# A change to a kernel

A Trainium2 kernel in raw Bass. Each change is traced through the code before it is run; then its result is given, and at the end why.

## The inputs

From the reference program:

~~~python
D_MODEL = 1024
BATCH = 1
SEQ = 512
DEPTH = 2
RW_HEADS = 8
RW_HEAD_DIM = 64
RW_WIDTH = RW_HEADS * RW_HEAD_DIM
RW_DECAY_RANK = 64
RW_ICLR_RANK = 64
RW_GATE_RANK = 128
RW_COLS = 3 * RW_WIDTH + RW_DECAY_RANK + RW_ICLR_RANK + RW_GATE_RANK
RW_GN_EPS = 64e-5
RET_HEADS = 4
RET_QK_DIM = 64
RET_V_DIM = 128
RET_QK_WIDTH = RET_HEADS * RET_QK_DIM
RET_V_WIDTH = RET_HEADS * RET_V_DIM
RET_COLS = 2 * RET_QK_WIDTH + 2 * RET_V_WIDTH
RET_CHUNK = 128
ROPE_BASE = 10000.0
SG_GROUPS = 4
SG_CHUNK = 128
SG_WIDTH = 512
SG_GROUP_DIM = SG_WIDTH // SG_GROUPS
SG_COLS = 2 * SG_WIDTH
N_BRANCH = 3
BRANCH_WIDTH = 512
GATE_COLS = N_BRANCH * D_MODEL
IN_COLS = RW_COLS + RET_COLS + SG_COLS + GATE_COLS
D_FF = 2816
CONV_WIDTH = 3
EPS = 1e-6
N_HEADS = 4
HEAD_DIM = 64
BR_WIDTH = N_HEADS * HEAD_DIM
N_BRANCH_2 = 5
N_MEM = 256
ROPE_THETA = 10000.0
Q_BLOCK = 128
DSA_TOPK_MAX = 256
IDX_HEADS = 4
IDX_DIM = 32
KV_LATENT = 128
NSA_KV_DIM = 64
CMP_LEN = 32
CMP_STRIDE = 16
def setup_inputs(seed=0):
    out = dict(first_inputs(seed))
    for name, value in second_inputs(seed + 1).items():
        if name != "x":
            out[name + "_2"] = value
    return out
def setup_inputs(seed=0):
    import zlib
    import numpy as np
    out = dict(_drawn_inputs(seed))
    spreads = {}
    factors = {'rw_w_up': 8.0,
     'rw_a0': 4.8,
     'rw_k_k': 4.971,
     'rw_k_a': 4.233,
     'rw_lnx_g': 4.426,
     'rw_lnx_b': 8.0,
     'sg_ln_g': 5.07,
     'sg_ln_b': 8.0,
     'ffn_conv_b': 3.88,
     'norm_g_2': 3.821,
     'kv_norm_2': 8.0,
     'nsa_pe_k_2': 8.0,
     'nsa_pe_v_2': 3.962,
     'nsa_wc1_k_2': 2.726,
     'nsa_wc2_k_2': 2.73,
     'mem_norm_2': 8.0,
     'final_norm_2': 2.788}
    for name, (base, spread) in spreads.items():
        noise = np.random.default_rng([zlib.crc32(name.encode()), seed]).standard_normal(out[name].shape)
        drawn = base * np.exp(spread * noise) if base else spread * noise
        out[name] = jnp.asarray(drawn.astype(out[name].dtype))
    for name, factor in factors.items():
        out[name] = (out[name] * factor).astype(out[name].dtype)
    return out
~~~

## The kernel

This version passes the check below. Parts that the changes do not touch are left out, as marked.

~~~python
from contextlib import ExitStack, contextmanager
import numpy as np
import concourse.bass as bass
import concourse.mybir as mybir
F32 = mybir.dt.float32
F32R = mybir.dt.float32r
I32 = mybir.dt.int32
ALU = mybir.AluOpType
ACT = mybir.ActivationFunctionType
AX = mybir.AxisListType
P = 128
T = 512
D = 1024
KD = D // P
DEPTH = 2
CH = 128
NCH = T // CH
RING = 4
# ... lines 19 to 98 left out
    def settle(self):
        self.engine.wait_ge(self.sem, self.n)
# ... lines 101 to 105 left out
        self.stack, self.used, self.count = ExitStack(), [], 0
# ... lines 107 to 109 left out
    stack, side = ExitStack(), "ab"[ENDED.count % 2]
    ENDED.count += 1
    sems = {name: stack.enter_context(nc.semaphore(f"{name}_{side}")) for name in names if not (landed and name in LANDED)}
# ... lines 113 to 119 left out
    ENDED.stack, ENDED.used = stack, list(sems.values())
LANDED = [f"landed{s}" for s in range(RING)]
def slot(core, s, width):
    return core.slots[:, s * width:(s + 1) * width]
def load_ahead(sp, sems, core, split, unit, blocks, landed):
    sp.wait_ge(sems["split"], split)
    for n in range(RING):
        sp.dma_start(slot(core, n, blocks * P), unit(n)).then_inc(landed[n], 16)
def stream(sp, sems, core, unit, count, blocks=KD, ring=RING, freed="split", ahead=False):
# ... lines 129 to 147 left out
                      core.wh[:, half, 0:width].bitcast(F32), ALU.subtract).then_inc(sems["split"], 1)
# ... lines 149 to 166 left out
    dve.tensor_tensor(core.wl[:, 0, at], raw[:, at], core.wh[:, 0, at].bitcast(F32), ALU.subtract).then_inc(sems["split"], 1)
# ... lines 168 to 171 left out
        pe.wait_ge(sems["split"], 1)
def three_passes(pe, bank, core, half, h_ready=None, firsts=None):
# ... lines 174 to 184 left out
def project(pe, sems, core, count, h_ready=None):
    def tile(s, split, evacuated, h_ready=None):
        if h_ready is None:
            pe.wait_ge(sems["split"], split)
# ... lines 189 to 229 left out
def spread_root(pe, sems, core, first=0, bank=7):
# ... lines 231 to 235 left out
def opening_round(act, sems, core, gain, high):
    for k in range(KD):
        act.mul(high[:, k, :], core.x[:, k, :], gain[:, k:k + 1]).then_inc(sems["u_rounded"], 1)
        if k == 0:
            act.wait_ge(sems[LANDED[0]], 16)
            first_high(act, sems, core, slot(core, 0, KD * P))
        if k == 1:
            other_high(act, sems, core, slot(core, 0, KD * P))
# ... lines 244 to 248 left out
def opening_split(dve, sems, core, gain, high, low):
    for k in range(KD):
# ... lines 251 to 253 left out
        if k == 0:
            first_low(dve, sems, core, slot(core, 0, KD * P))
        if k == 1:
            other_low(dve, sems, core, slot(core, 0, KD * P))
# ... lines 258 to 260 left out
def norm_scale(dve, sems, own, x, root, gain, out, tiles=KD):
# ... lines 262 to 268 left out
def norm_raw(dve, sems, core, gain, tmp, k):
# ... lines 270 to 273 left out
def norm_high(act, sems, core, tmp, k):
    act.wait_ge(sems["raw"], k + 1)
    act.copy(core.hh[:, k, :], tmp[:, k % 4, :]).then_inc(sems["h_rounded"], 1)
def norm_low(dve, sems, core, tmp, k):
# ... lines 278 to 287 left out
def fill_table():
    slots = [(("tail", n), KD) for n in range(3)]
# ... lines 290 to 304 left out
def rwkv(nc, core, layer, b, units, loads, y, landed, first_gates):
    par, small, con, banks = core.par, core.small, core.con, core.banks
# ... lines 307 to 311 left out
    kk, grow, tmp = core.x[:, 0:4, :], core.x[:, 4:8, :], y
# ... lines 313 to 355 left out
    u_high, u_low = b["u_high"], b["u_low"]
    gain, norm_tmp = par[:, PAR1["norm1"]:PAR1["norm1"] + 8], b["norm_tmp"]
    with phase(nc, *LANDED, "projected", "evacuated", "scaled", "mixed", "rounded", "split", *NORM, *OPENING, "params", "x_spilled",
# ... lines 359 to 361 left out
               "own", "own_act", landed=landed) as (block, sems):
        @block.sync
        def _(sp):
            def load(s):
                tile = RW_ORDER[s] if s < RW_TILES else s
                sp.dma_start(slot(core, s % RING, KD * P), units(tile)).then_inc(sems[LANDED[s % RING]], 16)
            def spill(s):
                if RW_TILES <= s < count:
                    sp.wait_ge(sems["evacuated"], s + 1)
                    landed = core.last_spill if s == count - 1 else sems[f"spilled{s % 2}"]
                    sp.dma_start(core.p_spill[s - RW_TILES], staging[:, s % 2, :]).then_inc(landed, 16)
# ... lines 373 to 375 left out
            for s in range(RING, count):
                sp.wait_ge(sems["split"], s - RING + 1)
                load(s)
                spill(s - 6)
            sp.wait_ge(sems["split"], count - 2)
            sp.dma_start(early_gate(core, 0), first_gates(0)).then_inc(core.early[0], 16)
# ... lines 382 to 384 left out
            sp.dma_start(early_gate(core, 1), first_gates(1)).then_inc(core.early[1], 16)
# ... lines 386 to 391 left out
        def _(pe):
            def tile_block(s, kb):
                if s == 0:
                    await_first(pe, sems, kb)
                elif kb == 0:
                    pe.wait_ge(sems["split"], s + 1)
# ... lines 398 to 427 left out
            for s in range(RW_TILES):
                for kb in range(KD):
                    tile_block(s, kb)
                if s == 3:
                    pe.wait_ge(sems["params"], 16 * len(loads))
# ... lines 433 to 462 left out
            def pairs(g, left, n):
# ... lines 464 to 502 left out
            def recur(piece):
# ... lines 504 to 509 left out
                first, second = banks[6], banks[7]
# ... lines 511 to 616 left out
        def _(act):
            own = Own(act, sems["own_act"])
            opening_round(act, sems, core, gain, u_high)
# ... lines 620 to 689 left out
            def steps(name):
# ... lines 691 to 740 left out
        def _(dve):
            own = Own(dve, sems["own"])
            opening_split(dve, sems, core, gain, u_high, u_low)
# ... lines 744 to 751 left out
            for s in range(RW_TILES):
# ... lines 753 to 757 left out
                if s < 4:
                    norm_raw(dve, sems, core, gain, norm_tmp, 2 * s)
                    norm_raw(dve, sems, core, gain, norm_tmp, 2 * s + 1)
# ... lines 761 to 767 left out
                if s == 5:
                    dve.wait_ge(sems["params"], 16 * len(loads))
# ... lines 770 to 917 left out
class Extra:
    def __init__(self, unit, first, count, slots, banks, staging, early=()):
        self.unit, self.first, self.count, self.banks, self.staging = unit, first, count, banks, staging
        self.early, self.skip = early, len(early)
        self.blocks, self.done = slots_of(slots, count)
# ... lines 923 to 925 left out
    def raw(self, core, t):
        return self.early[t][0] if t < self.skip else slot(core, (t - self.skip) % RING, KD * P)
def extra_load(sp, sems, core, e, t):
    sp.dma_start(e.raw(core, t), e.unit(e.first + t)).then_inc(sems[LANDED[(t - e.skip) % RING]], 16)
def extra_first_loads(sp, sems, core, e):
    for t in range(e.skip, e.skip + RING):
# ... lines 932 to 937 stand in the diff
    def spill(t):
        if t >= 0:
            sp.wait_ge(sems["evacuated"], t + 1)
            sp.dma_start(core.g_spill[e.first + t], e.staging[t % 2]).then_inc(sems[SPILLED[t % 2]], 16)
    if not begun:
        extra_first_loads(sp, sems, core, e)
    for t in range(e.skip + RING, e.count):
        sp.wait_ge(sems["split"], t - RING + 1)
# ... lines 946 to 951 left out
def extra_products(pe, sems, core, e, name):
    for n in range(e.pe_at, min(e.pe_at + e.blocks[name], KD * e.count)):
        t, k = divmod(n, KD)
        if k == 0:
            pe.wait_ge(sems["split"], t + 1)
            if t >= len(e.banks):
                pe.wait_ge(sems["evacuated"], t - len(e.banks) + 1)
        mm = block_passes(pe, e.bank(t)[:, :], core, t % 2, k, core.hh[:, k, :], core.hl[:, k, :], k == 0, k == KD - 1)
        if k == KD - 1:
            mm.then_inc(sems["projected"], 1)
    e.pe_at += e.blocks[name]
def extra_high(act, sems, core, e, t):
    if t < e.count:
        if t < e.skip:
            act.wait_ge(e.early[t][1], e.early[t][2])
        else:
            act.wait_ge(sems[LANDED[(t - e.skip) % RING]], 16 * (1 + (t - e.skip) // RING))
        if t >= 2:
            act.wait_ge(sems["projected"], t - 1)
        act.copy(core.wh[:, t % 2, 0:KD * P], e.raw(core, t)).then_inc(sems["rounded"], 1)
# ... lines 972 to 979 left out
def extra_highs(act, sems, core, e, name):
    while e.high_at < e.done.get(name, 0):
        extra_high(act, sems, core, e, e.high_at + 2)
        e.high_at += 1
def extra_low(dve, sems, core, e, t):
    if t < e.count:
        dve.wait_ge(sems["rounded"], t + 1)
        dve.tensor_tensor(core.wl[:, t % 2, 0:KD * P], e.raw(core, t), core.wh[:, t % 2, 0:KD * P].bitcast(F32), ALU.subtract)\
            .then_inc(sems["split"], 1)
# ... lines 989 to 992 left out
def branches(nc, core, b, y_rw, y, y_sg, e, first_gates):
    con, banks, ident, par, small = core.con_b, core.banks, core.ident, core.par, core.small_b
    p_rs, tmp, root, ws = b["p_rs"], b["tmp"], b["root"], b["ws"]
# ... lines 996 to 1006 left out
    with phase(nc, *EXTRA, "tables", "qk_landed", "v_landed", "sv_landed", "su_landed", "g_landed", "small_landed", "mean_mm",
# ... lines 1008 to 1034 left out
        def _(pe):
            def fill(n):
                extra_products(pe, sems, core, e, n)
# ... lines 1038 to 1118 left out
            for h in range(4):
                pe.matmul(banks[sum_banks[h]][:, :], core.ones[:, :], tmp[:, h, :], start=True, stop=True).then_inc(sems["summed"], 1)
# ... lines 1121 to 1130 left out
        def _(act):
# ... lines 1132 to 1135 left out
            extra_high(act, sems, core, e, 0)
            extra_high(act, sems, core, e, 1)
# ... lines 1138 to 1187 left out
        def _(dve):
            own = Own(dve, sems["own"])
# ... lines 1190 to 1202 left out
            def norm_pair(m):
# ... lines 1204 to 1209 left out
                dve.tensor_tensor(y_rw[:, m, :], tmp[:, m, :], b["D"][:, m, :], ALU.mult).then_inc(sems["rw_done"], 1)
            def square_and_gate(c):
                t = slice(c * CH, (c + 1) * CH)
                dve.wait_ge(sems["y_out"], 2 * (c + 1))
                dve.tensor_tensor(tmp[:, :, t], y[:, :, t], y[:, :, t], ALU.mult).then_inc(sems["squared"], 1)
# ... lines 1215 to 1218 left out
            for m in range(4):
# ... lines 1220 to 1223 left out
                dve.tensor_tensor(root[:, m, :], tmp[:, m, :], tmp[:, m, :], ALU.mult).then_inc(sems["centred"], 1)
# ... lines 1225 to 1245 left out
            causal = con[:, CONST1B["incl_su"]:CONST1B["incl_su"] + P].rearrange("p (o t) -> p o t", o=1).to_broadcast([P, 4, P])
# ... lines 1247 to 1292 left out
def merge(nc, core, layer, gates, branch, out_units, ys, highs, lows, blocks, merged, gate, part, following, stored, reload, loads=()):
    n_br = len(ys)
    kept = stored.shape[2]
    own = n_br - kept
    per = own + 1
    count = KD * per
    banks, x = core.banks, core.x
# ... lines 1300 to 1303 left out
    with nc.sbuf_tensor(f"squares{core.count}", [P, 3, T], F32) as core.squares, \
            phase(nc, *LANDED, "stored0", "stored1", "reloaded", "loaded", "gate_mm", "branch_mm", "rounded", "split", "gated", "opened",
                  "taken", "added", "y_rounded", "y_split", "m_rounded", "m_split", "projected", "x_added", *ROOT, *FIRSTS,
                  landed=core.landed[2]) as (block, sems):
# ... lines 1308 to 1315 left out
        def _(sp):
# ... lines 1317 to 1331 left out
            for n in range(RING, count + KD):
                sp.wait_ge(sems["split"], n - RING + 1)
# ... lines 1334 to 1339 left out
            if loads:
                sp.wait_ge(sems["loaded"], 16 * len(loads))
# ... lines 1342 to 1344 left out
        def _(pe):
            for n in range(count):
                d, i = divmod(n, per)
                if n:
                    pe.wait_ge(sems["split"], n + 1)
# ... lines 1350 to 1365 left out
            for d in range(KD):
                n = count + d
                pe.wait_ge(sems["split"], n + 1)
# ... lines 1369 to 1418 left out
        def _(dve):
            def low(n):
                if n < count + KD:
                    dve.wait_ge(sems["rounded"], n + 1)
                    dve.tensor_tensor(core.wl[:, n % 2, 0:width(n)], place(n), core.wh[:, n % 2, 0:width(n)].bitcast(F32),
                                      ALU.subtract).then_inc(sems["split"], 1)
# ... lines 1425 to 1471 left out
def ffn(nc, core, up_units, down_units, conv, high, low, landed, following, loads, rope=None, final=None):
    par, banks, x = core.par, core.banks, core.x
    count, down_w = 2 * FFN_TILES, DOWN * P
    total = count + len(DOWN_ORDER)
    gain = par[:, PAR1["norm2"]:PAR1["norm2"] + 8]
    core.count += 1
    with nc.sbuf_tensor(f"squares{core.count}", [P, 3, T], F32) as core.squares, \
            phase(nc, *LANDED, "projected", "evacuated", "scaled", "rounded", "split", *OPENING, "tapped", "silu", "own",
                  "product", "f_rounded", "f_split", "down_mm", "added", "loaded", "rope_loaded", "reduced", "tabled", "stored", "summed_f", "squared_f",
                  "sum_steps_f", "scaled_f", "rooted_f", *ROOT, landed=landed) as (block, sems):
# ... lines 1482 to 1489 left out
        def _(sp):
            stream(sp, sems, core, up_units, count, ahead=True)
            for n in range(count, total):
                d, half = DOWN_ORDER[n - count]
                sp.wait_ge(sems["split"], min(n - RING + 2, count) if n < count + RING else n - RING + 1)
# ... lines 1495 to 1502 left out
            if loads:
                sp.wait_ge(sems["loaded"], 16 * len(loads))
# ... lines 1505 to 1509 left out
        def _(pe):
            spread_root(pe, sems, core)
            project(pe, sems, core, count, sems["u_split"])
            for m, (d, half) in enumerate(DOWN_ORDER):
                n = count + m
                pe.wait_ge(sems["split"], n + 1)
# ... lines 1516 to 1530 left out
        def _(act):
            opening_round(act, sems, core, gain, core.hh)
# ... lines 1533 to 1572 left out
        def _(dve):
            own = Own(dve, sems["own"])
            def low_weights(n):
                if n < total:
                    dve.wait_ge(sems["rounded"], n + 1)
                    dve.tensor_tensor(core.wl[:, n % 2, 0:width(n)], place(n), core.wh[:, n % 2, 0:width(n)].bitcast(F32),
                                      ALU.subtract).then_inc(sems["split"], 1)
            opening_split(dve, sems, core, gain, core.hh, core.hl)
# ... lines 1581 to 1615 left out
            if final is not None:
                dve.wait_ge(sems["loaded"], 16 * len(loads))
# ... lines 1618 to 1641 left out
def split_weights(nc, core, blocks=KD):
    core.count = core.count + 1
    with nc.sbuf_tensor(f"weights_high{core.count}", [P, 2, blocks * P], F32R) as core.wh, \
            nc.sbuf_tensor(f"weights_low{core.count}", [P, 2, blocks * P], F32R) as core.wl:
        yield
def block1_layer(nc, core, layer, w, positions):
    with ExitStack() as outer:
        def buf(stack, name, shape, dt=F32):
            return stack.enter_context(nc.sbuf_tensor(f"{name}{layer}", [P] + shape, dt))
        core.hh, core.hl = buf(outer, "h_high1", [KD, T], F32R), buf(outer, "h_low1", [KD, T], F32R)
        y_rw = buf(outer, "y_rw", [4, T])
        u_high = nc.alloc_sbuf_tensor_at(f"u_high1{layer}", [P, KD, T], F32R, offset=next_address(nc))
        y_rs = buf(outer, "y_rs", [8, T])
        core.con = buf(outer, "con1_sb", [NCONST1])
# ... lines 1656 to 1661 left out
            b["u_low"] = nc.alloc_sbuf_tensor_at(f"u_low1{layer}", [P, KD, T], F32R, offset=next_address(nc))
# ... lines 1663 to 1691 left out
        def units(name, count):
            return lambda n: w[name][layer * count + n]
        one, other = core.landed[0:2]
        with split_weights(nc, core, 12), nc.sbuf_tensor(f"y_high1{layer}", [P, 12, T], F32R) as y_high, \
                nc.sbuf_tensor(f"y_low1{layer}", [P, 12, T], F32R) as y_low, nc.sbuf_tensor(f"gate1{layer}", [P, 4, T], F32) as gate, \
                nc.sbuf_tensor(f"stored1{layer}", [P, 2, 1, T], F32) as stored:
# ... lines 1698 to 1701 left out
    with nc.sbuf_tensor(f"h_high2{layer}", [P, KD, T], F32R) as core.hh, nc.sbuf_tensor(f"h_low2{layer}", [P, KD, T], F32R) as core.hl, \
            nc.sbuf_tensor(f"ffn_high{layer}", [P, FFN_TILES, T], F32R) as f_high, nc.sbuf_tensor(f"ffn_low{layer}", [P, FFN_TILES, T], F32R) as f_low, \
            nc.sbuf_tensor(f"conv{layer}", [P, 4, T], F32) as conv, split_weights(nc, core, DOWN):
        if layer + 1 < DEPTH:
            following, loads = (rwkv_units(w, layer + 1), KD, one), ((core.par[:, 0:NPAR1], w["par1"][layer + 1]),)
            rope, final = RopeTables(nc, w, positions, h_at), None
        else:
            following, loads = (lambda n: w["in2"][n], KD, one), ((core.par2[:, 0:NPAR2], w["par2"][0]),)
# ... lines 1710 to 1718 left out
def layout1(i):
# ... lines 1720 to 1723 left out
    gates = by_tiles(w_in[:, :, n_in:], KD).reshape(DEPTH, 3, KD, P, KD, P)
# ... lines 1725 to 1757 left out
N_BR2 = 5
N_STORED = 3
# ... lines 1760 to 1800 left out
        self.loads = ((self.positions, positions.to_broadcast([P, T])), (self.inv, w["con2"][:, CONST2["inv"]:CONST2["inv"] + 2]))
# ... lines 1802 to 1824 left out
        own(dve.scalar_tensor_tensor(out=a, in0=t, scalar=-(high, middle, low)[m - 6], in1=a, op0=ALU.mult, op1=ALU.add))
# ... lines 1826 to 1848 left out
        self.gain, self.next_gain, self.both = gain, next_gain, both
# ... lines 1850 to 1873 left out
def final_inverse(dve, sems, core, own):
    first, both, mean = (core.by_token[:, n * NCH:(n + 1) * NCH] for n in (1, 0, 2))
    dve.wait_ge(sems["sum_steps_f"], 1)
    own(dve.tensor_copy(first, both))
# ... lines 1878 to 1881 left out
    dve.wait_ge(sems["rooted_f"], 1)
    own(dve.reciprocal(mean, mean))
    own.settle()
    own(dve.tensor_tensor(both, both, mean, ALU.mult))
    own.settle()
# ... lines 1887 to 1893 stand in the diff
    def tile(name):
        return p[:, tl[name], :]
    def out(n):
        return tile(ORDER2[n])
    ckv, ka = tile("ckv"), b["dsa_k"]
    turning = [(tile(n), 16 if n[:3] == "idx" else 32, 2 if n[:3] == "idx" else 0, 64 if n == "kc_vc" else P) for n in TURNED]
# ... lines 1900 to 1912 left out
    with phase(nc, *LANDED, "projected", "evacuated", "scaled", "rounded", "split", *NORM, *OPENING, "params", "x_normed", "x_spilled",
# ... lines 1914 to 1917 left out
               "f_biased", "f_exped", "own", "own_act", landed=landed) as (block, sems):
# ... lines 1919 to 1925 left out
        def _(sp):
# ... lines 1927 to 1945 left out
            for n in range(RING, count):
                sp.wait_ge(sems["split"], n - RING + 1)
                sp.dma_start(slot(core, n % RING, KD * P), units(n)).then_inc(sems[LANDED[n % RING]], 16)
# ... lines 1949 to 1969 left out
                    sp.dma_start(wm, b["wm_dram"][:, 0:half_w]).then_inc(sems["wk_landed"], 16)
                if n == 27:
                    sp.wait_ge(sems["mk_mm"], 1)
                    sp.dma_start(wm, b["wm_dram"][:, half_w:2 * half_w]).then_inc(sems["wv_landed"], 16)
# ... lines 1974 to 1979 stand in the diff
        @block.tensor
        def _(pe):
            def memory_keys(m):
                for k in range(KD):
# ... lines 1984 to 1986 left out
            def values(name, done):
                for i in range(4):
                    for m in range(2):
                        mm = pe.transpose(banks[6 + i // 2][:, (i % 2) * 256 + m * P:(i % 2) * 256 + (m + 1) * P],
                                          p[:, tl[name] + m, i * P:(i + 1) * P], core.eye[:, :])
# ... lines 1992 to 1999 left out
            def beside(n):
# ... lines 2001 to 2005 left out
                if n == 5:
                    pe.wait_ge(sems["params"], 16 * len(loads))
                if n == 8:
# ... lines 2009 to 2011 left out
                    pe.matmul(banks[6][:, :], core.ones[:, :], tmp[:, 2, :], start=True, stop=True).then_inc(sems["ckv_sum"], 1)
                if n == 12:
                    pe.wait_ge(sems["ckv_normed"], 1)
                    for m in range(2):
                        at = SMALL2["w_uk"] + m * P
                        pe.matmul(banks[6 + m][:, :], small[:, at:at + P], ckv, start=True, stop=True).then_inc(sems["ka_mm"], 1)
# ... lines 2018 to 2089 left out
            for n in range(count):
                if n:
                    pe.wait_ge(sems["split"], n + 1)
# ... lines 2093 to 2107 left out
        def _(act):
            own = Own(act, sems["own_act"])
            def beside(n):
# ... lines 2111 to 2113 left out
                if n == 7:
                    await_tile(act, "ckv")
                    act.wait_ge(sems["normed"], KD)
                    act.activation(tmp[:, 2, :], ckv, ACT.Square).then_inc(sems["ckv_squared"], 1)
# ... lines 2118 to 2186 left out
            opening_round(act, sems, core, gain, u_high)
            for n in range(count):
# ... lines 2189 to 2195 left out
                if n < 4:
                    norm_high(act, sems, core, tmp, 2 * n)
                    norm_high(act, sems, core, tmp, 2 * n + 1)
                beside(n)
        @block.vector
        def _(dve):
            own = Own(dve, sems["own"])
            def beside(n):
# ... lines 2204 to 2208 left out
                if n in TURN_AT:
                    r = TURN_AT.index(n)
                    x, _, at, rows = turning[r]
                    if r == 0:
                        dve.wait_ge(sems["params"], 16 * len(loads))
# ... lines 2214 to 2241 left out
                    x = tile("kc_vc")
# ... lines 2243 to 2253 left out
            opening_split(dve, sems, core, gain, u_high, u_low)
            for n in range(count):
# ... lines 2256 to 2261 left out
                if n < 4:
                    norm_raw(dve, sems, core, gain, tmp, 2 * n)
                    norm_raw(dve, sems, core, gain, tmp, 2 * n + 1)
                    norm_low(dve, sems, core, tmp, 2 * n)
                    norm_low(dve, sems, core, tmp, 2 * n + 1)
# ... lines 2267 to 2273 left out
def attention(nc, core, b, pairs, forgotten, e, first_gates):
    banks, ident = core.banks, core.ident2
    stats, probs, turned, score = b["stats"], b["probs"], b["probsT"], b["score"]
    firsts = [n for n in range(len(pairs)) if pairs[n]["first"]] + [len(pairs)]
    steps = [(n, i) for one, following in zip(firsts, firsts[1:]) for i in range(4) for n in range(one, following)]
# ... lines 2279 to 2292 left out
    with phase(nc, *EXTRA, "cum_mm", "cum_out", "logit_mm", "masked", "exped", "inverted", "ready", "scaled", "t_mm", "t_out", "pv_mm",
# ... lines 2294 to 2300 left out
        def _(pe):
# ... lines 2302 to 2346 left out
            for s in around:
# ... lines 2348 to 2351 left out
                extra_products(pe, sems, core, e, ("early", s))
                values(s - 2)
                extra_products(pe, sems, core, e, s)
        @block.scalar
        def _(act):
# ... lines 2357 to 2380 left out
            extra_high(act, sems, core, e, 0)
            extra_high(act, sems, core, e, 1)
# ... lines 2383 to 2393 left out
        def _(dve):
            own = Own(dve, sems["own"])
# ... lines 2396 to 2428 left out
            def rank(r):
                if r:
                    dve.wait_ge(sems["replaced"], 3 * r)
                for i in range(1, 4):
                    dve.max(b["top"][:, i, :], score(i)).then_inc(sems["ranked"], 1)
# ... lines 2434 to 2454 left out
def stick_breaking(nc, core, b, p, e):
    con, banks = b["con"], core.banks
    tl = TILES2
    width = [T - j * P for j in range(4)]
    at = [sum(width[:j]) for j in range(5)]
    zs, soft = b["z"], b["soft"]
# ... lines 2461 to 2467 stand in the diff
        start = CONST2["causal"] + 384 - i * P
        return con[:, start:start + (i + 1) * P]
    def z_bank(j):
        at = 384 if j == 3 else 0
        return banks[(0, 1, 2, 1)[j]][:, at:at + width[j]]
    with phase(nc, *EXTRA, "rel_mm", "rel_out", "weighted", "z_mm", "z_out", "logged", "soft", "cum_mm", "less", "weights", "pv_mm", "y_out", "own", "own_act") as (block, sems):
        @block.sync
        def _(sp):
            extra_transfers(sp, sems, core, e)
# ... lines 2477 to 2496 stand in the diff
            logits(0)
            extra_products(pe, sems, core, e, "lead")
            for h in range(4):
# ... lines 2500 to 2507 stand in the diff
                for j in range(4):
                    bank, c = cum[j]
                    mm = pe.matmul(banks[bank][:, c:c + width[j]], suffix, span(soft, h, j), start=True, stop=(j == 3))
                    for later in range(j + 1, 4):
# ... lines 2512 to 2515 left out
                extra_products(pe, sems, core, e, h)
# ... lines 2517 to 2524 left out
        def _(act):
# ... lines 2526 to 2528 left out
            def logarithm(h):
                if h >= 2:
                    act.wait_ge(sems["pv_mm"], h - 1)
                for j in range(4):
                    act.wait_ge(sems["z_mm"], 4 * h + j + 1)
# ... lines 2534 to 2539 stand in the diff
            def relu(i):
                for h in range(4):
                    n = 4 * (i - 1) + h
# ... lines 2543 to 2551 stand in the diff
                if h < 3:
                    relu(h + 1)
                    logarithm(h + 1)
                extra_highs(act, sems, core, e, h - 1 if h else "lead")
                act.wait_ge(sems["less"], h + 1)
# ... lines 2557 to 2559 left out
        def _(dve):
            own = Own(dve, sems["own"])
# ... lines 2562 to 2575 left out
            def weigh(i):
                for h in range(4):
                    n = 4 * (i - 1) + h
                    dve.wait_ge(sems["rel_out"], n + 1)
                    wi = b["tm_s"][:, i, IDX_W + h:IDX_W + h + 1]
                    r = rel[:, h, 0:(i + 1) * P]
                    if h == 0:
                        dve.tensor_scalar(score(i), r, wi, None, ALU.mult).then_inc(sems["weighted"], 1)
                    else:
                        dve.wait_ge(sems["weighted"], n)
                        dve.scalar_tensor_tensor(out=score(i), in0=r, scalar=wi, in1=score(i), op0=ALU.mult, op1=ALU.add)\
# ... lines 2587 to 2595 stand in the diff
                    weigh(h + 1)
                dve.wait_ge(sems["cum_mm"], h + 1)
                for j in range(4):
                    bank, c = cum[j]
                    own(dve.scalar_tensor_tensor(out=span(zs, h, j), in0=banks[bank][:, c:c + width[j]], scalar=-1.0,
                                                 in1=span(zs, h, j), op0=ALU.mult, op1=ALU.add))
                own.tell(sems["less"])
                if h < 3:
                    softplus(h + 1)
                extra_lows(dve, sems, core, e, h - 1 if h else "lead")
                dve.wait_ge(sems["pv_mm"], h + 1)
                m, lo = h // 2, 64 * (h % 2)
# ... lines 2608 to 2613 stand in the diff
    def __getitem__(self, at):
        rows, tiles, tokens = at
        if isinstance(tiles, slice):
            if tiles.start < Q_TILES:
                return self.queries[rows, tiles, tokens]
            return self.others[rows, tiles.start - Q_TILES:tiles.stop - Q_TILES, tokens]
        return self.queries[rows, tiles, tokens] if tiles < Q_TILES else self.others[rows, tiles - Q_TILES, tokens]
def block2_layer(nc, core, layer, w, con, tables):
    with ExitStack() as outer:
        def buf(stack, name, shape, dt=F32, rows=P):
            return stack.enter_context(nc.sbuf_tensor(f"{name}{layer}", [rows] + shape, dt))
        tl = TILES2
        queries = buf(outer, "queries", [Q_TILES, T])
        core.hh, core.hl = buf(outer, "h_high3", [KD, T], F32R), buf(outer, "h_low3", [KD, T], F32R)
        inner = outer.enter_context(ExitStack())
        extra_low = nc.alloc_sbuf_tensor_at(f"extra_low{layer}", [P, 2, KD * P], F32R, offset=next_address(nc))
        u_high = nc.alloc_sbuf_tensor_at(f"u_high2{layer}", [P, KD, T], F32R, offset=next_address(nc))
        u_low = nc.alloc_sbuf_tensor_at(f"u_low2{layer}", [P, KD, T], F32R, offset=next_address(nc) + 4 * KD * T)
        others = buf(inner, "others", [STORED2 - Q_TILES, T])
        p = TwoBuffers(queries, others)
        b = {"con": con, "tables": tables, "w1_dram": w["w1_2"][layer], "wm_dram": w["wm2"][layer], "mem_dram": w["mem"]}
        b["tm_fv"], b["tm_sv"] = (p[:, tl[n]:tl[n] + 2, :].rearrange("p a (c n) -> p (a c) n", c=2) for n in ("fox_v", "sb_v"))
        b["tm_kv"], b["tm_s"] = wide(p[:, tl["vs_vw"], :], 4), buf(inner, "tm_s", [4, N_SCALARS])
        b["mem_k"], b["mem_v"] = buf(inner, "mem_k", [2, N_MEM]), buf(inner, "mem_v", [2, 256])
# ... lines 2638 to 2656 stand in the diff
                b["z"] = core.ring[:, 0:2560].rearrange("p (h n) -> p h n", h=2)
                b["soft"] = core.ring[:, 2560:5120].rearrange("p (h n) -> p h n", h=2)
                def score(i):
                    start = 5120 + i * (i + 1) // 2 * P
                    return core.ring[:, start:start + (i + 1) * P]
                b["score"] = score
                core.slots = x_flat
# ... lines 2664 to 2672 stand in the diff
                b["probsT"] = core.ring[:, 6 * T:10 * T].rearrange("p (a h t) -> p a h t", a=2, h=2)
                def causal(i):
                    at = CONST2["causal"] + 384 - i * P
                    return con[:, at:at + (i + 1) * P]
                def grow(i):
                    return (i + 1) * P
                def pair(name, m, k, values, mask, keys=grow, triangle=None, row=None, first=True, last=True):
                    return {"q": p[:, tl[name + "_q"] + m, :], "k": k, "values": values, "mask": mask, "keys": keys,
                            "triangle": triangle, "row": row, "first": first, "last": last,
                            "out": p[:, tl[name + "_q"] + m, :], "z": p[:, tl[name + "_z"] + m, :]}
                forgotten = [p[:, tl[n], :] for n in ("ckv", "idx_q")] + [b["cum"][:, n, :] for n in range(2)]
                pairs = []
                for m in range(2):
# ... lines 2686 to 2692 left out
                    pairs.append(pair("nsa", m, p[:, tl["kw"], :], lambda h, j: b["tm_kv"][:, j, 64:128], lambda h, i: causal(i),
                                      row=gate(2), first=False))
                def head(values, m):
                    return lambda h, j: values[:, j, (2 * m + h) * 64:(2 * m + h + 1) * 64]
                for m in range(2):
                    pairs.append(pair("fox", m, p[:, tl["fox_k"] + m, :], head(b["tm_fv"], m),
                                      lambda h, i, m=m: forgotten[2 * m + h][:, 0:(i + 1) * P], triangle=causal(0)))
                for m in range(2):
                    pairs.append(pair("mem", m, b["mem_k"][:, m, :], head(b["mem_v"], m), lambda h, i: core.zeros[:, 0:N_MEM],
                                      keys=lambda i: N_MEM))
                for m in range(2):
# ... lines 2704 to 2710 stand in the diff
        merged, gate = queries[:, 0:KD, :], queries[:, KD:KD + 4, :]
        following, loads = None, ()
        if layer + 1 < DEPTH:
            following = (lambda n: w["in2"][(layer + 1) * IN2_TILES + n], KD, core.landed[0])
            loads = ((core.par[:, 0:NPAR2], w["par2"][layer + 1]),)
        with split_weights(nc, core, 2 * N_BR2), nc.sbuf_tensor(f"y_high2{layer}", [P, 10, T], F32R) as y_high, \
                nc.sbuf_tensor(f"y_low2{layer}", [P, 10, T], F32R) as y_low, nc.sbuf_tensor(f"part2{layer}", [P, 2, T], F32) as part, \
                nc.sbuf_tensor(f"stored2{layer}", [P, 2, N_STORED, T], F32) as stored:
            ys, highs, lows = ([a[:, 2 * n:2 * n + 2, :] for n in range(N_BR2)] for a in (queries, y_high, y_low))
            merge(nc, core, layer, gates, lambda d: w["branch2"][layer * KD + d], lambda d: w["out2"][layer * KD + d], ys, highs, lows, 2,
                  merged, gate, part, following, stored, ((core.x[:, :, :], core.x_spill),), loads)
def layout2(i):
# ... lines 2723 to 2742 left out
    gates = by_tiles(c["merge"], KD).reshape(DEPTH, N_BR2, KD, P, KD, P)
# ... lines 2744 to 2755 left out
def program(nc, w, positions, out):
    core = Core()
    ENDED.stack, ENDED.used, ENDED.count = ExitStack(), [], 0
    core.x_spill = nc.dram_tensor("x_spill", (P, KD, T), F32, kind="Internal").ap()
    core.g_spill = nc.dram_tensor("g_spill", (KD * N_STORED, P, T), F32, kind="Internal").ap()
    core.t_spill = nc.dram_tensor("t_spill", (P, 4, T), F32, kind="Internal").ap()
    core.p_spill = nc.dram_tensor("p_spill", (RET_TILES + SG_TILES, P, T), F32, kind="Internal").ap()
    with ExitStack() as stack:
        def buf(ctx, name, shape):
            return ctx.enter_context(nc.sbuf_tensor(name, [P] + shape, F32))
        core.x, core.ring = buf(stack, "x", [KD, T]), buf(stack, "ring", [RING_COLUMNS])
# ... lines 2767 to 2772 stand in the diff
                                                     buf(stack, "tiny", [128]))
        core.bank_pairs = [stack.enter_context(nc.psum_tensor(f"banks{n}", [P, 2 * T], F32)) for n in range(4)]
        core.banks = [core.bank_pairs[n // 2][:, (n % 2) * T:(n % 2 + 1) * T] for n in range(8)]
        core.gains, core.both_gains, core.zeros = buf(stack, "gains", [2 * KD]), buf(stack, "both_gains", [KD]), buf(stack, "zeros", [N_MEM])
        gains = core.gains
        core.par2 = buf(stack, "par2_sb", [NPAR2])
        core.eye, core.by_token = buf(stack, "eye", [P]), buf(stack, "by_token", [3 * NCH + 1])
        with ExitStack() as ctx:
            core.par = buf(ctx, "par1_sb", [NPAR1])
            with nc.sbuf_tensor("squares0", [P, 3, T], F32) as core.squares, \
                    phase(nc, "x0", "x1", "x2", "x3", "loaded", "filled", *ROOT) as (block, sems):
                @block.sync
                def _(sp):
                    for n in range(4):
                        sp.dma_start(core.x[:, 2 * n:2 * n + 2, :], w["x"][:, 2 * n:2 * n + 2, :]).then_inc(sems[f"x{n}"], 16)
                    loads = ((core.par[:, 0:NPAR1], w["par1"][0]), (core.eye[:, :], w["con1"][:, CONST1["ident"]:CONST1["ident"] + P]),
# ... lines 2789 to 2791 left out
                    for n in range(RING):
                        sp.dma_start(slot(core, n, KD * P), rwkv_units(w, 0)(n)).then_inc(core.landed[0][n], 16)
                    sp.wait_ge(sems["loaded"], 16 * len(loads))
# ... lines 2795 to 2820 left out
            core.extra_high = nc.alloc_sbuf_tensor_at("extra_high", [P, 2, KD * P], F32R, offset=next_address(nc))
# ... lines 2822 to 2847 left out
~~~

## The check

Each version is built for the chip and then run in the instruction-level simulator with its race detector on. The run must end, and the outputs must be finite and agree with the reference within bounds. A version can fail by a data race, a semaphore race, a deadlock, NaN or inf, wrong values, a read of memory that it has not written, or a refusal by the build. The simulator fills memory that was never written with NaN and refuses most reads of bytes that still belong to an earlier tile.

## Change 1, to the kernel above

~~~diff
--- before.py
+++ after.py
@@ -932,6 +932,8 @@
         extra_load(sp, sems, core, e, t)
 def early_gate(core, t):
     return core.ring[:, (3 + t) * KD * P:(4 + t) * KD * P]
+def early_stick(core, t):
+    return core.ring[:, (RING + t) * KD * P:(RING + t + 1) * KD * P]
 def load_merge(sp, core, n, slot_w, width, src):
     sp.dma_start(core.ring[:, n * slot_w:n * slot_w + width], src).then_inc(core.landed[2][n], 16)
 def extra_transfers(sp, sems, core, e, begun=False):
@@ -1887,7 +1889,7 @@
 UNSCALED = 8
 TURNED = ("kc_vc", "ks", "idx_q", "idx_k", "dsa_q", "dsa_q1", "nsa_q", "nsa_q1")
 TURN_AT = (5, 6, 7, 8, 9, 10, 11, 12, 15, 16)
-def project2(nc, core, units, b, p, gain, tmp, u_high, u_low, loads, landed, last_gain=None):
+def project2(nc, core, units, b, p, gain, tmp, u_high, u_low, loads, landed, first_gates, last_gain=None):
     con, small, par, banks, tables = b["con"], core.small, core.par, core.banks, b["tables"]
     tl, count = TILES2, IN2_TILES
     at_order = {name: n for n, name in enumerate(ORDER2)}
@@ -1974,6 +1976,8 @@
                 if n == 30:
                     sp.wait_ge(sems["mv_mm"], 1)
                     sp.dma_start(w1, b["w1_dram"]).then_inc(sems["w1_landed"], 16)
+                    for t in range(2):
+                        sp.dma_start(early_stick(core, t), first_gates(t)).then_inc(core.early_stick[t], 16)
             sp.wait_ge(sems["params"], 16 * len(loads))
             sp.wait_ge(sems["index_copied"], 16)
             sp.wait_ge(sems["ks_copied"], 16)
@@ -2461,7 +2465,7 @@
     suffix, strict01, strict_neg = (con[:, CONST2[n]:CONST2[n] + P] for n in ("suffix", "strict01", "strict_neg"))
     def span(buf, h, j):
         return buf[:, h % 2, at[j]:at[j + 1]]
-    cum = [(4, 0), (5, 0), (6, 0), (6, 256)]
+    cum, rel_banks = [(4, 0), (5, 0), (6, 0), (6, 256)], (0, 1, 2, 6)
     rel, score = b["rel"], b["score"]
     qi, ki = p[:, tl["idx_q"], :], p[:, tl["idx_k"], :]
     def causal(i):
@@ -2477,20 +2481,20 @@
         @block.tensor
         def _(pe):
             def index_products(i):
+                pe.wait_ge(sems["z_out"], 4 * i)
+                if i > 1:
+                    pe.wait_ge(sems["less"], i - 1)
                 for h in range(4):
-                    if h < 3:
-                        pe.wait_ge(sems["z_out"], 4 * (i - 1) + (1, 4, 3)[h])
-                    else:
-                        pe.wait_ge(sems["rel_out"], 4 * (i - 1) + 1)
-                    pe.matmul(banks[h % 3][:, 0:(i + 1) * P], qi[32 * h:32 * h + 32, i * P:(i + 1) * P],
+                    pe.matmul(banks[rel_banks[h]][:, 0:(i + 1) * P], qi[32 * h:32 * h + 32, i * P:(i + 1) * P],
                               ki[32 * h:32 * h + 32, 0:(i + 1) * P], start=True, stop=True).then_inc(sems["rel_mm"], 1)
             def logits(h):
                 m, lo = h // 2, 64 * (h % 2)
                 q, k = p[lo:lo + 64, tl["sb_q"] + m, :], p[lo:lo + 64, tl["sb_k"] + m, :]
                 for j in range(4):
                     if h and j < 3:
-                        pe.wait_ge(sems["rel_out"], 4 * (h - 1) + (4, 2, 3)[j])
+                        pe.wait_ge(sems["rel_out"], 4 * (h - 1) + j + 1)
                     if j == 3:
+                        extra_products(pe, sems, core, e, ("first", h - 1))
                         pe.wait_ge(sems["z_out"], 4 * h + 2)
                     pe.matmul(z_bank(j), k[:, j * P:(j + 1) * P], q[:, j * P:], start=True, stop=True)\
                         .then_inc(sems["z_mm"], 1)
@@ -2500,8 +2504,8 @@
                 m, lo = h // 2, 64 * (h % 2)
                 if h < 3:
                     index_products(h + 1)
-                    extra_products(pe, sems, core, e, ("first", h))
                     logits(h + 1)
+                    pe.wait_ge(sems["rel_out"], 4 * (h + 1))
                 pe.wait_ge(sems["soft"], h + 1)
                 if h:
                     pe.wait_ge(sems["less"], h)
@@ -2534,6 +2538,8 @@
                     own(act.mul(span(zs, h, j), z_bank(j), SCALE))
                     own(act.activation(span(soft, h, j), z_bank(j), ACT.Abs, scale=SCALE))
                     own.tell(sems["z_out"])
+                if h == 0:
+                    extra_high(act, sems, core, e, 1)
                 own(act.activation(whole(soft, h), whole(soft, h), ACT.Exp, scale=-1.0))
                 own.settle()
                 act.activation(whole(soft, h), whole(soft, h), ACT.Ln, bias=core.ones[:, 0:1]).then_inc(sems["logged"], 1)
@@ -2543,9 +2549,8 @@
                     act.wait_ge(sems["rel_mm"], n + 1)
                     if i > 1:
                         act.wait_ge(sems["weighted"], n - 3)
-                    act.activation(rel[:, h, 0:(i + 1) * P], banks[h % 3][:, 0:(i + 1) * P], ACT.Relu).then_inc(sems["rel_out"], 1)
+                    act.activation(rel[:, h, 0:(i + 1) * P], banks[rel_banks[h]][:, 0:(i + 1) * P], ACT.Relu).then_inc(sems["rel_out"], 1)
             extra_high(act, sems, core, e, 0)
-            extra_high(act, sems, core, e, 1)
             logarithm(0)
             for h in range(4):
                 extra_evacuations(act, sems, core, e, h - 1 if h else "lead")
@@ -2587,9 +2592,11 @@
                             .then_inc(sems["weighted"], 1)
                 dve.wait_ge(sems["weighted"], 4 * i)
                 own(dve.scalar_tensor_tensor(out=score(i), in0=score(i), scalar=IDX_SCALE, in1=causal(i), op0=ALU.mult, op1=ALU.add))
-            own(dve.tensor_copy(score(0), causal(0)))
             extra_low(dve, sems, core, e, 0)
             extra_low(dve, sems, core, e, 1)
+            own.settle()
+            dve.wait_ge(sems["split"], 2)
+            own(dve.tensor_copy(score(0), causal(0)))
             softplus(0)
             for h in range(4):
                 if h < 3:
@@ -2608,6 +2615,12 @@
                 dve.tensor_tensor(p[lo:lo + 64, tl["sb_q"] + m, :], banks[7][lo:lo + 64, :], p[lo:lo + 64, tl["sb_z"] + m, :],
                                   ALU.mult).then_inc(sems["y_out"], 1)
             dve.wait_ge(sems["y_out"], 4)
+def beside_attention(steps):
+    slots = []
+    for s in range(-2, steps + 3):
+        early, late = (0, 0) if s < 0 else (2, 2) if s < 16 else (2, 1) if s < 32 else (1, 1)
+        slots += [(("early", s), early), (s, late)]
+    return slots
 class TwoBuffers:
     def __init__(self, queries, others):
         self.queries, self.others = queries, others
@@ -2638,19 +2651,19 @@
         b["dsa_k"], b["dsa_v"] = buf(inner, "dsa_k", [2, T]), buf(inner, "dsa_v", [4, 256])
         b["cmp_k"], b["cmp_v"] = buf(inner, "cmp_k", [N_CMP]), buf(inner, "cmp_v", [64], rows=N_CMP)
         b["f_abs"], b["f_log"] = buf(inner, "f_abs", [4, 4]), buf(inner, "f_log", [4, 4])
+        def gates(n):
+            return w["gates2"][layer * (KD * N_BR2) + n]
+        def stored_gate(t):
+            return gates(t // N_STORED * N_BR2 + N_BR2 - N_STORED + t % N_STORED)
         with split_weights(nc, core), nc.sbuf_tensor(f"norm_tmp3{layer}", [P, 4, T], F32) as tmp:
             loads = ((core.small[:, 0:NSMALL2], w["small2"][layer]), (tables[:, :, :], core.t_spill))
             if layer == 0:
                 loads += ((con[:, :], w["con2"]),)
             project2(nc, core, lambda n: w["in2"][layer * IN2_TILES + n], b, p,
                      core.par[:, PAR2["norm"]:PAR2["norm"] + KD] if layer else core.both_gains[:, :], tmp, u_high, u_low,
-                     loads, core.landed[0], None if layer else core.gains[:, 0:KD])
-        def gates(n):
-            return w["gates2"][layer * (KD * N_BR2) + n]
-        def stored_gate(t):
-            return gates(t // N_STORED * N_BR2 + N_BR2 - N_STORED + t % N_STORED)
+                     loads, core.landed[0], stored_gate, None if layer else core.gains[:, 0:KD])
         x_flat = core.x[:, :, :].rearrange("p a t -> p (a t)")
-        beside_stick = 5
+        beside_stick = 6
         with ExitStack() as stack:
             b["cum"], b["stats"] = buf(stack, "cum", [2, T]), buf(stack, "stats", [3, 6])
             with ExitStack() as scratch:
@@ -2664,9 +2677,10 @@
                 core.wh = core.extra_high
                 with nc.sbuf_tensor(f"rel{layer}", [P, 4, T], F32) as b["rel"], nc.sbuf_tensor(f"stick_low{layer}", [P, 2, KD * P], F32R) as core.wl:
                     stick_breaking(nc, core, b, p, Extra(
-                        stored_gate, 0, beside_stick, [("lead", 8), *((slot, n) for h in range(4) for slot, n in ((("first", h), 2 if h < 3 else 0),
-                                                                                                  (h, 6 if h < 3 else 8)))],
-                        core.banks[3:4], [p[:, tl[n], :] for n in ("ckv", "kc_vc")]))
+                        stored_gate, 0, beside_stick, [(("first", -1), 2), ("lead", 8), *((slot, n) for h in range(4) for slot, n in (
+                            (("first", h), 3 if h < 3 else 0), (h, 7 if h < 3 else 8)))],
+                        core.banks[3:4], [p[:, tl[n], :] for n in ("ckv", "kc_vc")],
+                        [(early_stick(core, t), core.early_stick[t], 16 * (layer + 1)) for t in range(2)]))
                 core.wl = extra_low
                 b["top"] = buf(scratch, "top", [4, 8])
                 b["probs"] = [buf(scratch, f"probs{n}", [2, T]) for n in range(3)]
@@ -2704,7 +2718,7 @@
                     pairs.append(pair("dsa", m, b["dsa_k"][:, m, :], head(b["dsa_v"], m), lambda h, i: b["score"](i)))
                 attention(nc, core, b, pairs, forgotten, Extra(
                     stored_gate, beside_stick, KD * N_STORED - beside_stick,
-                    [(slot, 2 if n >= 0 else 0) for n in range(-2, 4 * len(pairs) + 3) for slot in (("early", n), n)],
+                    beside_attention(4 * len(pairs)),
                     core.banks[7:8], [core.ring[:, n * T:(n + 1) * T] for n in range(2)]), gates)
                 core.slots = core.ring
         inner.close()
@@ -2767,6 +2781,7 @@
         core.slots = core.ring
         core.count = 0
         core.landed = [[stack.enter_context(nc.semaphore(f"{side}_{name}")) for name in LANDED] for side in ("one", "other", "third")]
+        core.early_stick = [stack.enter_context(nc.semaphore(f"early_stick{n}")) for n in range(2)]
         core.last_spill = stack.enter_context(nc.semaphore("last_spill"))
         core.early = [stack.enter_context(nc.semaphore(f"early_gate{n}")) for n in range(2)]
         core.root, core.ones, core.eps, core.tiny = (buf(stack, "root", [T]), buf(stack, "ones", [P]), buf(stack, "eps", [2]),
~~~

### Trace

1. Hunks in order.
- `early_stick(core, t)` names ring columns 4096:5120 and 5120:6144.
- `project2` gains `first_gates`. At n == 30, after the `w1` load, it issues two DMAs on `core.early_stick[t]`.
- `rel_banks = (0, 1, 2, 6)` replaces `h % 3`.
- `index_products` waits on `z_out` 4i and `less` i-1. `logits` waits on `rel_out` 4(h-1)+j+1.
- The call `extra_products(("first", h - 1))` moves inside `logits`, at j == 3. A wait on `rel_out` 4(h+1) is added before the suffix products.
- `extra_high(1)` moves into `logarithm(0)`. `score(0)` is written after `split` 2.
- `beside_attention` is new. `gates` and `stored_gate` move above `project2`. `beside_stick` goes from 5 to 6.
- The stick `Extra` gets the slots 2, 8, then (3, 7) three times, then (0, 8), and an early list.
- Two semaphores are added.

2. Do the early tiles keep their bytes until they are read? In the stick phase `soft` is ring 2560:5120, so its odd half is 3840:5120 and covers `early_stick(0)`. Scalar writes that half in `logarithm(1)`, after `relu(1)` has waited on `rel_mm`. PE reaches `index_products(1)` after "lead", whose block n=8 waits on `split` 2. Both low parts are therefore finished. `score` starts at 5120, over `early_stick(1)`; `dve.wait_ge(sems["split"], 2)` precedes `score(0)`, and that split needed `rounded` 2, so Scalar's read is over too.

3. Early semaphores: one +16 per layer on each, with threshold `16 * (layer + 1)`, that is 16 and then 32. They are allocated in `program` before use. Each has one DMA in flight, so the full count means landed, as the Trainium skill's DMA page requires.

4. Does ring 4096:6144 hold anything in `project2` at n == 30? The weight slots take 0:4096. The places of `w1` and `wm` are in left-out lines, so this stays open, without a guess.

5. Bank 6, shared by rel h=3 and the suffix sums. For i=1 no suffix product has been issued. For i=2 the wait is `less` 1, after Vector has read cum(0); for i=3 it is `less` 2. In the other direction, `pe.wait_ge(sems["rel_out"], 4 * (h + 1))` holds the suffix product until Scalar's relu has read bank 6. The four row tiles write four distinct banks, so the PSUM page's warning about row tiles in one bank is not met among them.

6. Banks 0, 1, 2: `z_out` 4i means that every z of head i-1 is read before rel is written. `logits` j=0,1,2 wait on rel h=0,1,2, which match banks 0,1,2. j=3 goes to bank 1 columns 384:512 after `z_out` 4h+2, when j=1 has been read. These orders hold.

7. Extra tile counts: 2 + 8 + 3·10 + 8 = 48 = 6·8 blocks, so all six tiles are covered. SP loads tiles 2 to 5 at once, and `range(e.skip + RING, e.count)` is range(6, 6), empty. The tail spills are in left-out lines.

8. Block numbers on PE, from `e.pe_at`:
- ("first", -1): 0-1; "lead": 2-9.
- ("first", 0): 10-12; slot 0: 13-19.
- ("first", 1): 20-22; slot 1: 23-29.
- ("first", 2): 30-32; slot 2: 33-39; slot 3: 40-47.

Tile starts are at n = 8, 16, 24, 32, 40. Each waits on `split` t+1 and, with one bank, on `evacuated` t.

9. First trip. In `logits(0)` blocks 0-1 need `split` 1, from `extra_high(0)` and `extra_low(0)`, both before the loops. z j=3 follows, then Scalar does `extra_high(1)`. Block 8 in "lead" needs `split` 2 and `evacuated` 1; `extra_evacuations("lead")` comes right after `logarithm(0)`. Nothing is circular here.

10. Middle trip. Block 16 falls in slot 0, after cum(0). `split` 3 comes from `extra_lows("lead")` in Vector's h=0, after `softplus(1)`, whose z products are already issued. `evacuated` 2 comes from Scalar's h=1 start, reached through `less` 1 and its weights. Block 24 in slot 1 has the same shape with `split` 4 and `evacuated` 3. Both proceed.

11. Does a tile start inside a "first" slot? Yes: n=32 is t=4, k=0, the third block of ("first", 2). It is called in `logits(3)` at j == 3, before the matmul giving the sixteenth `z_mm`. The lines are `pe.wait_ge(sems["split"], t + 1)`, value 5, and `pe.wait_ge(sems["evacuated"], t - len(e.banks) + 1)`, value 4.

12. Who gives `evacuated` 4? Tile 3 ends at n=31, just before. Scalar at h=2 began with `extra_evacuations(..., 1)`, and after slot 1 there are 30 blocks, so three tiles are finished. Scalar then does `relu(3)` and `logarithm(3)`. The next evacuation call is at h=3. `logarithm(3)` at its j=3 does `act.wait_ge(sems["z_mm"], 16)`. That matmul stands behind block 32 on PE. Scalar waits for PE and PE for Scalar.

13. Could the hidden `slots_of` rescue it by counting tile 3 as done at slot 1? Then the evacuation at Scalar's h=2 start would need `projected` 4 from n=31. But that block is behind `logits(3)` j=0's `rel_out` 9, which Scalar gives only in the later `relu(3)`. That is circular as well.

14. `split` 5 independently: `extra_high(4)` is asked for by `extra_highs(..., 1)`, which stands after `logarithm(3)`. Vector's `extra_lows(..., 1)` stands after `softplus(3)`, itself needing `logarithm(3)`. A second cycle through the same point.

15. Was this present before? The old slots were 8, then (2, 6) repeated, so the "first" slots began tiles at n = 8, 16 and 24. At n=24 (t=3) the old waits were `split` 4 and `evacuated` 3, given by Vector's h=1 and by Scalar's h=2 start before `relu(3)`. The new sizes put a start one tile later in the same trip, where its evacuation cannot yet have happened.

16. `beside_attention`: for 4·pairs steps the early/late sizes rise to 2+2, then 2+1, then 1+1. Its `Extra` now covers 18 tiles from tile 6. It is only reached after the stick phase.

17. Weighing: the ring overlap of step 4 is open but unproven. The cycle at block 32 in the first layer's stick phase lies on every schedule, since each engine runs these waits in program order. The forecast is a deadlock: PE waiting on `evacuated` 4 and `split` 5, Scalar on `z_mm` 16, Vector on the logarithm of head 3.

Verdict before the run: it deadlocks (chance of passing: 5 in 100).

### Result

The version deadlocked.

~~~text
DeadlockException: Deadlock detected!
simulate(): machine quiescent with 11 timeline(s) still parked — deadlock:
  Core 0: PE waits for DVE, DVE waits for PE.
  The program has branches, so an instruction said to be still to come may never run.
  Core 0: PE is stuck at I-18900 (EventSemaphore, just before kernel.py:151): split_a (Sem198) is 4 and must be >= 5. DVE I-19292 (TensorTensor, kernel.py:989) would add 1, but comes 16 instructions after I-19271, where DVE is stuck; 1 more instruction would add to it.
  Core 0: DVE is stuck at I-19271 (TensorScalarPtr, kernel.py:2607): cum_mm_a (Sem183) is 2 and must be >= 3. PE I-18918 (Matmult, kernel.py:2514) would add 1, but comes 15 instructions after I-18900, where PE is stuck; 1 more instruction would add to it.
  Core 0: PL is stuck at I-19320 (EventSemaphore, just after kernel.py:115): barrier_Pool_Activation_PE_DVE_SP_gather (Sem96) is 0 and must be >= 4. SP I-19317 (Drain, just after kernel.py:943) would add 1, but comes 5 instructio
~~~

## Trying a fix

Steps 11 to 14 found this. PE at line 151 reads `split_a` 4, needs 5: block 32. Vector, the message adds, stands earlier, at `cum_mm_a` 2 of 3, before `softplus(3)` and `extra_lows`. Slot ("first", 2) must stop at block 31; slot 2 must take block 32.

~~~diff
--- before.py
+++ after.py
@@ -2679,5 +2679,5 @@
                     stick_breaking(nc, core, b, p, Extra(
                         stored_gate, 0, beside_stick, [(("first", -1), 2), ("lead", 8), *((slot, n) for h in range(4) for slot, n in (
-                            (("first", h), 3 if h < 3 else 0), (h, 7 if h < 3 else 8)))],
+                            (("first", h), (3, 3, 2, 0)[h]), (h, (7, 7, 8, 8)[h])))],
                         core.banks[3:4], [p[:, tl[n], :] for n in ("ckv", "kc_vc")],
                         [(early_stick(core, t), core.early_stick[t], 16 * (layer + 1)) for t in range(2)]))
~~~

The total stays 48 and only block 32 moves, behind head 2's suffix products. Then `cum_mm` 3 frees Vector for `softplus(3)` and low part 4, and `z_mm` 16 frees Scalar, whose h=3 evacuation gives `evacuated` 4. Hidden risks remain: the bytes under the early tiles in `project2`, the tail spills when the transfer loop is empty, and `beside_attention`, whose three-block steps let tiles start inside an early slot, perhaps before their bank can be evacuated. Chance of passing: 66 in 100.

The patched version passed the check.

The run confirms that the counts 3, 3, 2, 0 and 7, 7, 8, 8 end the deadlock, and that none of the forecast's hidden risks fails this check; the patched version was not run on a chip. It is a cure that adds no wait. One block of ("first", 2) is given up and no longer stands ahead of head 2's suffix products. The hunks of `early_stick` and `beside_attention` ran only together with the rest, so none is proven alone.

## Why change 1 failed

The deciding rule comes from the code: each engine takes its waits in program order, so a tile may start only in a slot where its suppliers, before they supply it, need nothing that stands behind it on PE. Before the change, ("first", 2) opened tile 3, whose `split` 4 and `evacuated` 3 both come before Vector and Scalar need anything of `logits(3)`. The cycle is independent of timing, so a chip would hang too; the Trainium skill's page on debugging hangs names unsatisfiable waits as a cause.

The trace in hindsight. Steps 11 to 14 decided it. Step 17 is false in "Vector on the logarithm of head 3": Vector stops earlier in h = 2, at its wait on `cum_mm`. It is also false in "PE waiting on `evacuated` 4 and `split` 5": the split wait comes first and PE stops there. Step 4 rested on left-out lines; the patched version keeps those early loads, so the simulator found no fault there, which settles nothing about the chip. Step 13 covered an unseen `slots_of` by a hypothetical. Step 16 is false in "rise": every step from 0 on had 2+2 before the change, and the new sizes stay at 2+2 up to step 15 and then fall to 2+1 and 1+1.

To carry over. When blocks of a side job are re-divided among slots or a slot moves ahead of a product, number the blocks and find the slot holding each tile's first block. Then check that the engines supplying that tile's `split` and `evacuated` do not first need a product standing behind it.
